# A change to a kernel

A Trainium2 kernel in Tile. Each change is traced through the code before it is run; then its result is given, and at the end why.

## The inputs

From the reference program:

~~~python
D_MODEL = 1024
BATCH = 1
SEQ = 512
DEPTH = 1
DEC_BATCH = 1
DEC_SEQ = 32
PAST_LEN = 128
CHUNK = 64
PLE_DIM = 256
M_HEADS = 4
M_INNER = 2 * D_MODEL
M_HD = M_INNER // M_HEADS
CONV_W = 4
H_EXPAND = 128
H_WIDTH = D_MODEL
H_HEADS = H_WIDTH // H_EXPAND
IN_SIZES = (M_INNER, M_INNER, M_INNER, M_HEADS, M_HEADS, H_WIDTH, H_WIDTH, H_WIDTH, H_WIDTH, D_MODEL, D_MODEL)
N_IN = 3 * M_INNER + 2 * M_HEADS + 4 * H_WIDTH + 2 * D_MODEL
EPS = 1e-6
kernel_name = 'mlstm_hgrn2_gated_stream_step'
_drawn_inputs = setup_inputs
def setup_inputs(seed: int = 0) -> dict:
    key = jax.random.key(seed)
    ks = jax.random.split(key, 32)
    nrm = lambda k, s, sc: jax.random.normal(k, s, jnp.float32) * sc
    return {
        'x_prompt': nrm(ks[0], (BATCH, SEQ, D_MODEL), 1.0),
        'x_sample': nrm(ks[1], (DEC_BATCH, DEC_SEQ, D_MODEL), 1.0),
        'state_conv': nrm(ks[2], (DEPTH, DEC_BATCH, CONV_W - 1, M_INNER), 1.0),
        'state_mlstm_C': nrm(ks[3], (DEPTH, DEC_BATCH, M_HEADS, M_HD, M_HD), 0.05),
        'state_mlstm_n': nrm(ks[4], (DEPTH, DEC_BATCH, M_HEADS, M_HD), 0.05),
        'state_mlstm_m': nrm(ks[5], (DEPTH, DEC_BATCH, M_HEADS), 1.0),
        'state_hgrn': nrm(ks[6], (DEPTH, DEC_BATCH, H_HEADS, H_EXPAND, H_EXPAND), 0.1),
        'p_prompt': nrm(ks[7], (DEPTH, BATCH, SEQ, PLE_DIM), 1.0),
        'p_sample': nrm(ks[8], (DEPTH, DEC_BATCH, DEC_SEQ, PLE_DIM), 1.0),
        'norm_g': 1.0 + nrm(ks[9], (DEPTH, D_MODEL), 0.1),
        'w_in': nrm(ks[10], (DEPTH, D_MODEL, N_IN), D_MODEL ** -0.5),
        'b_ig': nrm(ks[11], (DEPTH, M_HEADS), 0.1),
        'b_fg': jnp.linspace(3.0, 6.0, M_HEADS)[None, :] + nrm(ks[12], (DEPTH, M_HEADS), 0.1),
        'conv_w': nrm(ks[13], (DEPTH, CONV_W, M_INNER), CONV_W ** -0.5),
        'conv_b': nrm(ks[14], (DEPTH, M_INNER), 0.02),
        'w_qm': nrm(ks[15], (DEPTH, M_HEADS, M_HD, M_HD), M_HD ** -0.5),
        'w_km': nrm(ks[16], (DEPTH, M_HEADS, M_HD, M_HD), M_HD ** -0.5),
        'mnorm_g': 1.0 + nrm(ks[17], (DEPTH, M_INNER), 0.1),
        'm_skip': 1.0 + nrm(ks[18], (DEPTH, M_INNER), 0.1),
        'w_brm': nrm(ks[19], (DEPTH, M_INNER, D_MODEL), M_INNER ** -0.5),
        'hgrn_lb': nrm(ks[20], (DEPTH + 1, H_WIDTH), 0.1),
        'hnorm_g': 1.0 + nrm(ks[21], (DEPTH, H_WIDTH), 0.1),
        'w_brh': nrm(ks[22], (DEPTH, H_WIDTH, D_MODEL), H_WIDTH ** -0.5),
        'w_out': nrm(ks[23], (DEPTH, D_MODEL, D_MODEL), D_MODEL ** -0.5),
        'w_ple': nrm(ks[24], (DEPTH, PLE_DIM, D_MODEL), PLE_DIM ** -0.5),
        'w_pg': nrm(ks[25], (DEPTH, D_MODEL, D_MODEL), D_MODEL ** -0.5),
        'final_g': 1.0 + nrm(ks[26], (D_MODEL,), 0.1),
    }
def setup_inputs(seed=0):
    import zlib
    import numpy as np
    out = dict(_drawn_inputs(seed))
    spreads = {}
    factors = {'state_hgrn': 8.0, 'm_skip': 3.442}
    for name, (base, spread) in spreads.items():
        noise = np.random.default_rng([zlib.crc32(name.encode()), seed]).standard_normal(out[name].shape)
        drawn = base * np.exp(spread * noise) if base else spread * noise
        out[name] = __import__('jax').numpy.asarray(drawn.astype(out[name].dtype))
    for name, factor in factors.items():
        out[name] = (out[name] * factor).astype(out[name].dtype)
    return out
~~~

## The kernel

This version passes the check below. Parts that the changes do not touch are left out, as marked.

~~~python
from contextlib import ExitStack, nullcontext
import numpy as np
import concourse.bass as bass
import concourse.tile as tile
from concourse import mybir
from concourse._compat import with_exitstack
F32 = mybir.dt.float32
F32R = mybir.dt.float32r
I32 = mybir.dt.int32
U8 = mybir.dt.uint8
AF = mybir.ActivationFunctionType
ALU = mybir.AluOpType
# ... lines 13 to 20 left out
MH = 4
HD = 512
KH = HD // P
HH = 8
NB = NP // P
VW = HD + 4
VS = (slice(0, HD // 2), slice(HD // 2, VW))
VN = (HD // 2, VW - HD // 2)
VP = (HD // 2, 0)
# ... lines 30 to 77 left out
def hybrid_step(ctx: ExitStack, tc: tile.TileContext, a, o):
    nc = tc.nc
    V, S, G, PE = nc.vector, nc.scalar, nc.gpsimd, nc.tensor
    cp = ctx.enter_context(tc.tile_pool(name="cp", bufs=1))
    gp = ctx.enter_context(tc.tile_pool(name="gp", bufs=1))
    wp = ctx.enter_context(tc.tile_pool(name="wp", bufs=NPIECE))
    xp = ctx.enter_context(tc.tile_pool(name="xp", bufs=KD // 2))
    sp = ctx.enter_context(tc.tile_pool(name="sp", bufs=NSLOT))
    tp = ctx.enter_context(tc.tile_pool(name="tp", bufs=2))
# ... lines 87 to 98 left out
    pd = ctx.enter_context(tc.tile_pool(name="pd", bufs=4, space=bass.MemoryType.PSUM))
    def slot(name, dt=F32):
# ... lines 101 to 106 left out
        return tp.tile(shape, dt, tag=tag or name, name=name, bufs=bufs)
    def joined(pn):
        return pn.rearrange("p a b -> p (a b)")[:, VP[0] : VP[0] + VW]
    def two(ap):
        return ap.rearrange("p (a b) -> p a b", a=2)
    def phalves(name):
        return [pd.tile([P, 512], F32, tag="h", name=f"{name}{b}") for b in range(2)]
    def half(b):
        return slice(b * TH, (b + 1) * TH)
    def paux(name):
        return psum["a"].tile([P, 2, 512], F32, tag="a", name=name)
# ... lines 118 to 158 left out
    def split_piece(raw, name, cols=WP, chunk=WP, eng=V, at=0):
        hi = ring_piece("wh", name + "h", at)
        lo = ring_piece("wl", name + "l", at)
        for c in range(0, cols, chunk):
            c = slice(c, min(c + chunk, cols))
# ... lines 164 to 172 left out
    def pwide(name):
        t = paux(name)
        return [t[:, b] for b in range(2)]
    def dense(w, off, step, m, xs, name, pool=None):
        both = (pool or phalves)(name)
# ... lines 178 to 220 left out
    gv = vec[:MH, V_GV : V_GV + 3]
# ... lines 222 to 231 left out
    def rms_cols(acc, blocks, name, pc=None):
        pc = pc or paux(name + "pc")
# ... lines 234 to 256 left out
    def conv_parts(ub):
        return (
            ((ub[:, 3:35], slice(0, NS)), (ub[:, 38 : 38 + TH - NS], slice(NS, TH))),
            ((ub[:, 38 + TH - NS : 550], slice(0, TH)),),
# ... lines 261 to 270 left out
    def conv_scale(ub):
        for d, c in ((slice(3, 35), slice(0, NS)), (slice(38, 550), slice(NS, T))):
# ... lines 273 to 291 left out
    st8 = [dict(ub=[], cc=[], cs=[], vt=[], z=[]) for _ in range(MH)]
    cmask = cp.tile([P, P], F32, tag="cm", name="cmask")
# ... lines 294 to 311 left out
        u = tp.tile([P, T + NS], F32, tag="bc", name=f"xu{k}")[:, :T]
# ... lines 313 to 330 left out
    class One:
# ... lines 332 to 353 left out
        def run(self, i):
            def go(pump=None):
                if i == 0:
                    self.ps = phalves(f"d{self.unit}")
                halves = (slice(0, self.cut), slice(self.cut, T))
# ... lines 359 to 373 left out
    def plain(t):
        return t, tuple(((t[:, b * TH : (b + 1) * TH], slice(0, TH)),) for b in range(2))
    class Two:
# ... lines 377 to 444 left out
        def run(self, form, half, start, after):
            def go(pump=None):
                if form == "a11":
                    self.ps = phalves(f"d{self.unit}")
# ... lines 449 to 451 left out
                for k in range(KD // 2):
                    xh, xl = self.moving(form, k)
                    c = slice(k * P, (k + 1) * P)
# ... lines 455 to 528 left out
    class Pump:
        def __init__(self, todo, staged=False, src=a["w_in"]):
# ... lines 531 to 552 left out
            self.parts = [e.stages(b[2]) if staged and b[2] else None for *_, b, e in order]
# ... lines 554 to 563 left out
        def stage(self, n, upto):
            while self.made[n] < min(upto, len(self.order)):
# ... lines 566 to 568 left out
                self.parts[i][n](self.raw)
# ... lines 570 to 659 left out
    def fill(h):
# ... lines 661 to 685 left out
        if h + 1 < MH:
# ... lines 687 to 691 left out
    def stage_gates(fg, ig):
        e, bl, *rr, m, em = (slot(f"row{i}")[:MH, :T] for i in range(KD))
        lf = wl = e
        nm = m
        ct = tp.tile([P, T + NS], F32, tag="bc", name="rst")
        rst = ct[:MH, :T]
        ct = tp.tile([P, T + NS], F32, tag="bc", name="d0")
        d0 = ct[:MH, :T]
        S.activation(fg, fg, AF.Identity, bias=gv[:, 1:2])
# ... lines 701 to 703 left out
        S.activation(e, e, AF.Ln, bias=1.0)
# ... lines 705 to 718 left out
        mo = small("mo", [MH, 2])
        V.tensor_copy(mo[:, 0:1], em[:, T - 1 : T])
        V.tensor_copy(mo[:, 1:2], em[:, NS - 1 : NS])
        for i in range(1, NB):
            for b in range(NB - i):
                c = slice(NS + b * P, NS + (b + 1) * P)
                V.tensor_scalar(rr[i][:, c], rr[i - 1][:, c], ble(b + i - 1), None, ALU.add)
        wir = small("wir", [MH, NS], bufs=1)
        V.tensor_scalar(nm, m, -1.0, None, ALU.mult)
        yield
        S.activation(em, em, AF.Exp, scale=-1.0)
        S.activation(wir, nm[:, :NS], AF.Exp, bias=gv[:, 2:3])
        for b in range(NB):
            c = slice(NS + b * P, NS + (b + 1) * P)
            S.activation(wl[:, c], rr[NB - 1 - b][:, c], AF.Exp, bias=nm[:, T - 1 : T])
        S.activation(wl[:, :NS], rr[0][:, :NS], AF.Exp, bias=nm[:, NS - 1 : NS])
        nm_d = dr.tile([MH, T + NS], F32, name="nm_d")
        nc.scalar.dma_start(nm_d[:, :T], nm)
# ... lines 737 to 739 left out
        r3t = small("r3", [MH, 3, 3 * NS], bufs=1, tag="kws")
        for i, r in enumerate((rr[0], wl, em)):
            r3 = r3t[:, i]
            G.tensor_copy(
                r3.rearrange("p (o t) -> p o t", o=3), r[:, :NS].rearrange("p (o t) -> p o t", o=1).to_broadcast([MH, 3, NS])
# ... lines 745 to 747 left out
    def stage_cols(rr, wl, em, r3s):
        pc = paux("cols")
        srcs = [(rr[i], b) for i in range(NB) for b in range(NB - i)] + [(wl, b) for b in range(NB)] + [(em, b) for b in range(NB)]
        for i, (r, b) in enumerate(srcs):
            PE.transpose(pc[:, 0, 4 * i : 4 * i + 4], r[:, NS + b * P : NS + (b + 1) * P], ident[:MH, :MH])
        for i, r in enumerate(r3s):
            PE.transpose(pc[: 3 * NS, 1, 4 * i : 4 * i + 4], r, ident[:MH, :MH])
        col = cp.tile([P, 18, MH], F32, name="col")
        V.tensor_copy(col.rearrange("p a b -> p (a b)"), pc[:, 0, :72])
        cols = cp.tile([3 * NS, 3, MH], F32, name="cols")
# ... lines 758 to 764 left out
        bc = tp.tile([P, T + NS], F32, tag="bc", name=f"bc{h}")
# ... lines 766 to 782 left out
    def triple(src, name, after=None):
# ... lines 784 to 838 left out
    def stage_scores(h):
# ... lines 840 to 847 left out
        for j in range(NB):
            pn = paux(f"sc{h}{j}")
            n = NP - j * P
            for f in range(KH):
                for i, (x, y) in enumerate(((0, 0), (0, 1), (1, 0))):
                    PE.matmul(
                        pn[:, 0, :n],
# ... lines 855 to 859 left out
            with tc.high_priority():
                V.tensor_tensor(dj[j], pn[:, 0, :n], dj[j], ALU.mult)
# ... lines 862 to 869 left out
        pn = paux(f"scs{h}")
        for f in range(KH):
            PE.matmul(
                pn[: 3 * NS, 0, :NS],
# ... lines 874 to 879 left out
        V.tensor_tensor(ds, pn[: 3 * NS, 0, :NS], ds, ALU.mult)
# ... lines 881 to 884 left out
    def last_memory(h, f, kw, vv):
        co = slot(f"Co{h}{f}")
        for g in range(2):
            pn = pd.tile([P, 512], F32, tag="h", name=f"C{h}{f}{g}")
            v, n = VS[g], VN[g]
            for b in range(NB):
                for j, (x, y) in enumerate(((0, 0), (0, 1), (1, 0))):
                    PE.matmul(
                        pn[:, :n], kw[b][x][:, f * P : (f + 1) * P], vv[b][y][:, v],
# ... lines 894 to 897 left out
            S.copy(co[:, v], pn[:, :n])
            nc.sync.dma_start(o["Cp"][h, f, :, v], co[:, v])
    def memory(h, f, kw, vv, pool=paux):
        pn = pool(f"C{h}{f}")
        whole = None if isinstance(pn, list) else joined(pn)
        pn = [t[:, VP[g] : VP[g] + VN[g]] for g, t in enumerate(pn if whole is None else [pn[:, 0], pn[:, 1]])]
        for b in range(NB):
            for g in range(2):
                for j, (x, y) in enumerate(((0, 0), (0, 1), (1, 0))):
                    PE.matmul(
                        pn[g],
                        kw[b][x][:, f * P : (f + 1) * P],
                        vv[b][y][:, VS[g]],
# ... lines 911 to 915 left out
        co = (eslot if h < MH - 1 else slot)(f"Co{h}{f}")
        with tc.high_priority():
            if whole is not None:
                S.copy(co[:, :VW], whole)
            else:
                for g in range(2):
                    S.copy(co[:, VS[g]], pn[g])
        nc.sync.dma_start(o["Cp"][h, f], co[:, :VW])
        yield
    kv_d = dr.tile([2 * NB, 2, P, VW], F32, name="kv_d")
    def mchain(h, pump):
# ... lines 927 to 929 left out
        for b in range(NB):
            yield KTGAP[h > 0][b]
            pt = paux(f"kt{h}{b}")
# ... lines 933 to 946 left out
        pt = paux(f"kts{h}")
# ... lines 948 to 951 left out
        with tc.high_priority():
            S.mul(kws, pt[: 3 * NS, 0, :], wc)
            lo = slice(2 * NS, 3 * NS)
            V.scalar_tensor_tensor(kws[lo], pt[lo, 0, :], wc[lo], kws[lo].bitcast(F32), ALU.mult, ALU.subtract)
        c0 = [eslot(f"c0{h}{f}") for f in range(KH)]
        for f in range(KH):
            nc.sync.dma_start(c0[f][:, :VW], a["C0"][h, f])
        def old(f):
# ... lines 960 to 964 left out
            with tc.high_priority():
                S.copy(ch[:, :VW], c0[f][:, :VW])
                V.tensor_tensor(cl[:, :VW], c0[f][:, :VW], ch[:, :VW].bitcast(F32), ALU.subtract)
# ... lines 968 to 972 left out
        for b in range(NB):
            yield VTGAP[h][b]
            pt = paux(f"vt{h}{b}")
            for f in range(KH):
                PE.transpose(pt[:, 0, f * P : (f + 1) * P], vt[f][:, NS + b * P : NS + (b + 1) * P], ident)
            vh, vl = (slot(f"v{n}{h}{b}", F32R)[:, VA : VA + VW] for n in "hl")
# ... lines 979 to 981 left out
            G.tensor_copy(vh[:, HD:VW], one4)
            G.tensor_copy(vl[:, HD:VW], zero4)
            vv.append((vh, vl))
        yield VTGAP[h][NB]
        pt = paux(f"vts{h}")
        vsm, copied = triple(vt, "vsm", t["copied"])
        for f in range(KH):
            PE.transpose(pt[: 3 * NS, 0, f * P : (f + 1) * P], vsm[:, f], ident)
        vs = small("vs", [3 * NS, VW], F32R, bufs=1)
        with tc.high_priority():
            S.copy(vs[:, :HD], pt[: 3 * NS, 0, :])
        G.tensor_copy(vs[:, HD:VW], vone)
        lo = slice(NS, 2 * NS)
        with tc.high_priority():
            low = V.tensor_tensor(vs[lo, :HD], pt[lo, 0, :], vs[lo, :HD].bitcast(F32), ALU.subtract)
        if h == 0:
            with tc.issue_after(low.ins):
                for k in THEN:
                    xf[k] = xf_sums(k)
        yield 4
        olds = [old(0), old(1)]
        def new_memory(f, g):
            pn = pd.tile([P, 512], F32, tag="h", name=f"Cs{h}{f}{g}")
            v, n = VS[g], VN[g]
            PE.matmul(pn[:, :n], kws[:, f * P : (f + 1) * P], vs[:, v], start=True, stop=True)
            with tc.high_priority():
                V.scalar_tensor_tensor(c0[f][:, v], c0[f][:, v], wi[:, NS - 1 : NS], pn[:, :n], ALU.mult, ALU.add)
            if g:
                nc.sync.dma_start(o["Cs"][h, f], c0[f][:, :VW])
        parts = [(f, g) for f in range(KH) for g in range(2)]
        if h == MH - 1:
            for b in range(NB):
                for i in range(2):
                    nc.sync.dma_start(kv_d[b, i, :, :HD], kw[b][i][:, :HD].bitcast(F32))
                    nc.sync.dma_start(kv_d[NB + b, i, :, :VW], vv[b][i][:, :VW].bitcast(F32))
        else:
            for f in range(KH):
                for _ in memory(h, f, kw, vv):
                    pass
                new_memory(*parts.pop(0))
        st, dss, qw = (t[k] for k in ("st", "dss", "qw"))
        stt = small("stat", [P, NB + 1, 2])
        den = small("den", [P, NB + 1])
        emc = small("emc", [P, NB + 1])
        V.memset(stt[:, NB, :], 1.0)
        V.memset(den[:, NB : NB + 1], 1.0)
        V.memset(emc[:, NB : NB + 1], 1.0)
        V.tensor_copy(emc[:, :NB], col[:, 14:18, h])
        V.tensor_copy(emc[:NS, NB : NB + 1], cols[:NS, 2, h : h + 1])
        def numbers(i, p, y):
            bs = small("bs", [P, 6])
            V.bn_stats(bs[:p], y[:p, :HD])
            V.bn_aggr(stt[:p, i, :], bs[:p])
            V.tensor_copy(den[:p, i : i + 1], y[:p, HD : HD + 1])
        yb = []
        olds += [old(2), old(3)]
        def sample():
            pn = paux(f"nm{h}{NB}")
            for f in range(KH):
                ch, cl = olds[f]
                last = f == KH - 1
                for g in range(2):
                    v, d = VS[g], slice(VP[g], VP[g] + VN[g])
                    if last:
                        PE.matmul(pn[:NS, g, d], dss, vs[:, v], start=False, stop=False)
                    for x, m in ((1, 1), (0, 2)) if last else ((0, 2), (1, 1)):
                        PE.matmul(
                            pn[: m * NS, g, d],
                            qw[:, f, :m].rearrange("p o t -> p (o t)"),
                            (ch, cl)[x][:, v],
                            start=(f == 0 and x == 0),
                            stop=(last and x == 0),
                        )
            ysm = slot(f"y{h}{NB}")
            G.memset(ysm[:, :HD], 0.0)
            with tc.high_priority():
                S.copy(ysm[:NS, :VW], joined(pn)[:NS])
                yl = slot(f"yl{h}")
                S.copy(yl[:NS, :VW], joined(pn)[NS : 2 * NS])
                V.tensor_tensor(ysm[:NS, :VW], ysm[:NS, :VW], yl[:NS, :VW], ALU.add)
                numbers(NB, NS, ysm)
            return ysm
# ... lines 1064 to 1085 stand in the diff
        n5 = NB + 1
        with tc.high_priority():
            V.scalar_tensor_tensor(den, den, -1.0, den, ALU.mult, ALU.max)
            V.tensor_tensor(den, den, emc, ALU.max)
            V.reciprocal(den, den)
            vr, rs = small("vr", [P, n5]), small("rs", [P, n5])
            V.tensor_tensor(vr, stt[:, :, 1], den, ALU.mult)
            V.tensor_tensor(vr, vr, den, ALU.mult)
            V.tensor_scalar(vr, vr, EPS, None, ALU.add)
            rsqrt(rs, vr, P, n5)
            V.tensor_tensor(rs, rs, den, ALU.mult)
            mrs = small("mrs", [P, n5], bufs=1)
            V.scalar_tensor_tensor(mrs, stt[:, :, 0], -1.0, rs, ALU.mult, ALU.mult)
            for i in range(n5):
                p = P if i < NB else NS
                y = yb[i][:p, :HD]
                if i % 2:
                    S.activation(y, y, AF.Identity, scale=rs[:p, i : i + 1], bias=mrs[:p, i : i + 1])
                else:
                    V.tensor_scalar(y, y, stt[:p, i, 0:1], rs[:p, i : i + 1], ALU.subtract, ALU.mult)
        hs = []
        for f in range(KH):
            yield max(GAPS[h] if f == 0 else 1, pump.when["z", f] - pump.done)
            ft = h * KH + f
            pt = paux(f"yt{ft}")
            for b in range(NB):
                PE.transpose(pt[:, 0, b * P : (b + 1) * P], yb[b][:, f * P : (f + 1) * P], ident)
            PE.transpose(pt[:, 1, :P], yb[NB][:, f * P : (f + 1) * P], ident)
            c, (z, act) = t["cc"][f], t["z"][f]
            with tc.issue_after(act.ins):
                S.mul(c[:, :T], c[:, :T], vcol(V_SK + ft))
            g = vcol(V_MG + ft)
            V.scalar_tensor_tensor(c[:, NS:T], pt[:, 0, :], g, c[:, NS:T], ALU.mult, ALU.add)
            V.scalar_tensor_tensor(c[:, :NS], pt[:, 1, :NS], g, c[:, :NS], ALU.mult, ALU.add)
            V.tensor_tensor(c[:, :T], c[:, :T], z[:, :T], ALU.mult)
            hs.append(split(c[:, :T], f"hm{ft}"))
        t["hs"] = hs
    def stage_br(h):
        hs = st8[h]["hs"]
        for u in range(4):
            w = weight(a["w_brm"][h, u], f"wbm{h}{u}", at=in_slots)
            for f in range(2):
                y = eslot(f"y{h}{u}{f}")[:, :T]
                if h:
                    nc.sync.dma_start(y, ya_d[u * 2 + f])
                acc = dense(w, f * P, 256, P, hs, f"ya{h}{u}{f}")
                for b in range(2):
                    if h == 0:
                        S.copy(y[:, half(b)], acc[b])
                    else:
                        V.tensor_tensor(y[:, half(b)], acc[b], y[:, half(b)], ALU.add)
                nc.sync.dma_start(ya_d[u * 2 + f], y)
            if h + 1 < MH and len(st8[h + 1]["cc"]) < KH:
                conv(h + 1)
        st8[h].clear()
        return made[f"wbm{h}31"][1]
    lb, lc = cp.tile([P, HH], F32, name="lb"), cp.tile([P, HH], F32, name="lc")
    def hgrn_bounds(decayed, masked):
        l0, l1 = vec[:, V_LB : V_LB + HH], vec[:, V_LB + HH : V_LB + 2 * HH]
        lm, le = small("lbm", [P, HH], bufs=1), small("lbe", [P, 2, HH], bufs=1)
        with tc.issue_after(masked.ins):
            V.tensor_tensor(lm, l0, l1, ALU.max)
            V.tensor_tensor(le[:, 0, :], l0, lm, ALU.subtract)
            V.tensor_tensor(le[:, 1, :], l1, lm, ALU.subtract)
        with tc.issue_after(decayed.ins):
            S.activation(le, le, AF.Exp)
        def rest():
            V.tensor_tensor(lm, le[:, 0, :], le[:, 1, :], ALU.add)
            V.reciprocal(lm, lm)
            V.tensor_tensor(lb, le[:, 0, :], lm, ALU.mult)
            V.tensor_tensor(lc, le[:, 1, :], lm, ALU.mult)
        return rest
    def level_masks():
        lmask = masks()
        sxt = tp.tile([P, T + NS], F32, tag="bc", name="sxt")[:, :P]
        nc.sync.dma_start(sxt, a["sxt"])
        G.memset(lmask[:, :, P:], 0.0)
        for i, c in enumerate(LEVELS):
            V.tensor_scalar(lmask[:, i, :P], sxt, float(c), None, ALU.is_ge)
            V.tensor_scalar(lmask[:NS, i, P:], sxt[:NS, :NS], float(c), None, ALU.is_ge)
        quads = tp.tile([P, TH], F32, tag="half", name="quads", bufs=3)[:, : 2 * NS].rearrange("p (a t) -> p a t", a=2)
        for r in range(4):
            q = slice(r * NS, (r + 1) * NS)
# ... lines 1169 to 1181 left out
    with tc.manual_schedule(engines={mybir.EngineType.Activation, mybir.EngineType.DVE, mybir.EngineType.PE}):
        warm = small("warm", [P, P], bufs=1, tag="vsm")
        V.memset(warm, 0.0)
        wps = paux("warm")
        for _ in range(WARM):
            PE.matmul(wps[:, 0, :P], warm, warm, start=True, stop=True)
        acc = [phalves("u0"), phalves("u1")]
        pc = paux("r0pc")
        u2 = paux("u2")
# ... lines 1191 to 1224 left out
        acc.append(phalves("u3"))
        steps(acc[3], w3, range(U3AT))
        pb = paux("r0pb")
# ... lines 1228 to 1250 left out
        gp = phalves("gates")
        steps(gp, wg, range(KD), 0, 36, 36)
        fg = slot("fg")[:MH, :T]
        ig = slot("ig")[:MH, :T]
# ... lines 1255 to 1309 left out
        with tc.issue_after(tails[1].ins), tc.issue_after(tails[2].ins):
            G.tensor_tensor(fg, fg, rb[:MH, :T], ALU.mult)
            G.tensor_tensor(ig, ig, rb[:MH, :T], ALU.mult)
# ... lines 1313 to 1346 left out
    chunks = ((slice(P, 2 * P), 1, 0), (slice(0, P), 0, 0), (slice(HB, HB + P), 0, 1), (slice(HB + P, T), 1, 1))
    csmp, wide = slice(NA, HB), slice(NA, NA + P)
    hs = [dict() for _ in range(HH)]
    gbs, yas = [None] * KD, [None] * KD
    def units():
# ... lines 1352 to 1366 left out
        def turned(t):
            return t, (
                ((t[:, HB - 1 : HB - 1 - TH : -1], slice(0, TH)),),
                ((t[:, HB - 1 - TH :: -1], slice(0, HB - TH)), (t[:, HB:T], slice(HB - TH, TH))),
# ... lines 1371 to 1402 left out
    with tc.manual_schedule(engines={mybir.EngineType.PE}):
        for h in range(MH):
# ... lines 1405 to 1425 left out
            if h < MH - 1:
# ... lines 1427 to 1432 left out
    anti = cp.tile([P, P], F32, tag="cm", name="anti")
    pick(anti, ALU.not_equal, 1 - P, 1, 1, 0.0, 1.0)
    ats = [tp.tile([P, NA + P], F32, tag="bc", name=f"at{i}") for i in range(2)]
    aas = tp.tile([P, 2, 2, P], F32, tag="kws", name="aas", bufs=1)
    kits = [small(f"kit{i}", [P, 2, P], tag="qw") for i in range(2)]
    kmos = tp.tile([P, 4, P], F32, tag="vs", name="kmos", bufs=1)
# ... lines 1439 to 1450 left out
    def chain(h):
# ... lines 1452 to 1464 left out
        for li, c in enumerate(LEVELS):
# ... lines 1466 to 1471 left out
            if li == 0:
                yield STEPS[li] - PDGAP
                advance(h, 0)
                pn = pone(f"pd{h}0"), pone(f"pd{h}1")
                for j in range(2):
                    for b in range(2):
                        x = slice(j * HB + b * P, j * HB + (b + 1) * P)
                        PE.matmul(pn[j][:, b * P : (b + 1) * P], kk[:, x], q0[:, x], start=True, stop=True)
                S.copy(at[:, :NA], pn[0][:, :NA])
                aa = aas[:, h % 2]
                V.tensor_tensor(
                    aa,
                    pn[1][:, :NA].rearrange("p (b t) -> p b t", b=2),
# ... lines 1485 to 1494 left out
            pn = pone(f"pl{h}{c}")
            if smp and not last:
                snapshot(li)
            if last:
                ps = pn[:, HB : HB + 5 * NS]
                PE.matmul(ps, early_k, early_q, start=True, stop=True)
            for b in range(2):
                PE.matmul(
                    pn[:, b * P : (b + 1) * P],
# ... lines 1504 to 1508 left out
            if last:
                PE.matmul(pn[:, NA:HB], kk[:, wide], qq[:, csmp], start=True, stop=True)
# ... lines 1511 to 1533 left out
            with tc.high_priority():
                if last:
                    V.copy_predicated(at[:NS, NA:HB], lmask[:NS, 0, P:], ps[:NS, NS : 2 * NS])
                    V.copy_predicated(at[:, NA:HB], lmask[:, li, P:], pn[:, NA:HB])
                V.copy_predicated(blocks2(at[:, :NA]), twice(lmask[:, li, :P]), blocks2(pn[:, :NA]))
# ... lines 1539 to 1558 left out
    def tail(h):
        tf, kk, qq, ii, at, aa, told, tsmp = (hs[h][k] for k in ("tf", "kk", "qq", "ii", "at", "aa", "told", "tsmp"))
        kt, it = kk[:, :NP], ii[:, :NP]
        kts, its = kits[h % 2][:, 0], kits[h % 2][:, 1]
# ... lines 1563 to 1583 left out
        for b in range(NB):
            c = slice(b * P, (b + 1) * P)
# ... lines 1586 to 1604 left out
        for b, (c, i, j) in enumerate(chunks):
            d = slice(b * P, (b + 1) * P)
# ... lines 1607 to 1657 left out
    with tc.manual_schedule(engines={mybir.EngineType.PE}):
        pump = Pump(list(hgrn), staged=True)
        stage_br(MH - 1)
# ... lines 1661 to 1710 left out
    for k in range(KD // 2):
        for f in (k, k + KD // 2):
# ... lines 1713 to 1719 left out
            c = one if f == k else slice(0, T)
# ... lines 1721 to 1740 left out
    kw, vv = xs[:NB], [tuple(x[:, VL : VL + VW] for x in t) for t in xs[NB:]]
    blocks = ((0, P), (P, P), (2 * P, TH - 2 * P))
    def pg_unit(b, f):
        c = slice(b * TH, (b + 1) * TH)
# ... lines 1745 to 1760 left out
    def norm_bcast(b, r):
        pb = paux(f"r1pb{b}")
# ... lines 1763 to 1765 left out
    def norm_out(b, pb):
        c = slice(b * TH, (b + 1) * TH)
# ... lines 1768 to 1771 left out
    def memories():
        for f in range(KH):
            if f < KH - 1:
                yield from memory(MH - 1, f, kw, vv, phalves)
            else:
                yield from last_memory(MH - 1, f, kw, vv)
    def reload(n):
# ... lines 1779 to 1781 left out
        else:
            nc.sync.dma_start(vv[b][i][:, :VW].bitcast(F32), kv_d[NB + b, i, :, :VW])
# ... lines 1784 to 1811 left out
def kernel(**inputs):
# ... lines 1813 to 1823 left out
    gv[:MH] = np.stack([x["b_ig"][0], x["b_fg"][0], x["state_mlstm_m"][0, 0]], axis=1)
# ... lines 1825 to 1831 left out
    c0 = np.zeros((MH, HD, VW), np.float32)
    c0[:, :, :HD] = x["state_mlstm_C"][0, 0].transpose(0, 2, 1)
    c0[:, :, HD] = x["state_mlstm_n"][0, 0]
    arrays = {
# ... lines 1836 to 1842 left out
        "w_qm": np.stack([_units(x["w_qm"][0, h], 256) for h in range(MH)]),
        "w_km": np.stack([_units(x["w_km"][0, h], 256) for h in range(MH)]),
        "w_brm": np.stack([_units(x["w_brm"][0, h * HD : (h + 1) * HD], 256) for h in range(MH)]),
# ... lines 1846 to 1849 left out
        "C0": c0.reshape(MH, KH, P, VW),
# ... lines 1851 to 1853 left out
    outs = {
        "y": (KD, P, T),
        "u": (P, 16, 2, 3),
        "m": (MH, 2),
        "Cp": (MH, KH, P, VW),
        "Cs": (MH, KH, P, VW),
# ... lines 1860 to 1872 left out
    for i, (c, s) in enumerate((("Cp", "Sp"), ("Cs", "Ss"))):
        ct = g[c].reshape(MH, HD, VW)
# ... lines 1875 to 1882 left out
~~~

## The check

Each version is built for the chip and then run in the instruction-level simulator with its race detector on. The run must end, and the outputs must be finite and agree with the reference within bounds. A version can fail by a data race, a semaphore race, a deadlock, NaN or inf, wrong values, a read of memory that it has not written, or a refusal by the build. The simulator fills memory that was never written with NaN and refuses most reads of bytes that still belong to an earlier tile. Tile gives a tile its slot at its first write; tiles of one tag take their slots in the order in which the code first writes them, while other ready work may be reordered; a deadlock over slots is found when the kernel is built. The race detector takes semaphore waits and drains, with what follows from them, as order. Queue order serves between TensorE's matmuls and transposes, except in the row-tile case below; on another engine it does not order a compute instruction's write after an earlier compute instruction's read, whatever the distance. It also counts as data races, when nothing orders them, two engines on one PSUM bank and 32-partition quadrant, reads included; two matmuls from different row tiles of one tiling mode into one bank and quadrant; and two Pool instructions in which different Q7 cores both read or both write the same 16 partitions, the cores being counted from each operand's start partition. A wait on an engine's compute instruction covers its earlier compute instructions. Most reads of SBUF or PSUM bytes last written under another tensor's name are refused, padding included.

## Change 1, to the kernel above

~~~diff
--- before.py
+++ after.py
@@ -1064,22 +1064,30 @@
         for i in range(NB):
             if i == NB - 1:
                 ysm = sample()
-            pn = paux(f"nm{h}{i}")
+            if i == 1:
+                pn, d = phalves(f"nm{h}{i}"), [slice(0, n) for n in VN]
+            else:
+                pn = paux(f"nm{h}{i}")
+                pn, whole, d = [pn[:, 0], pn[:, 1]], joined(pn), [slice(VP[g], VP[g] + VN[g]) for g in range(2)]
             for j in range(i + 1):
                 for g in range(2):
                     for q, (x, y) in enumerate(((0, 0), (0, 1), (1, 0))):
                         PE.matmul(
-                            pn[:, g, VP[g] : VP[g] + VN[g]],
+                            pn[g][:, d[g]],
                             st[j][x][:, (i - j) * P : (i - j + 1) * P],
                             vv[j][y][:, VS[g]],
                             start=(j == 0 and q == 0),
                             stop=(j == i and q == 2),
                         )
-                if parts and i and (h == MH - 1 or i > 1):
+                if parts and i:
                     new_memory(*parts.pop(0))
             y = slot(f"y{h}{i}")
             with tc.high_priority():
-                S.copy(y[:, :VW], joined(pn))
+                if i == 1:
+                    for g in range(2):
+                        S.copy(y[:, VS[g]], pn[g][:, d[g]])
+                else:
+                    S.copy(y[:, :VW], whole)
                 numbers(i, P, y)
             yb.append(y)
         yb.append(ysm)
~~~

### Trace

1. The diff, in order.
 - Allocation hunk: at `i == 1`, `pn` becomes two one-bank tiles from `phalves` (pool `pd`, tag "h", `bufs=4`) with `d = [slice(0, n) for n in VN]`. For other `i` it stays a two-bank `paux` tile (tag "a"), with `pn`, `whole` and `d` prepared as views.
 - Matmul hunk: the destination becomes `pn[g][:, d[g]]`.
 - `new_memory` hunk: the guard `(h == MH - 1 or i > 1)` is dropped, so heads 0 to 2 also pop parts at `i == 1`. Each pop takes one "h" tile.
 - Evacuation hunk: at `i == 1`, two ScalarE copies by half; otherwise one copy from `whole`.

2. Shapes. `HD = 512`, `VW = 516`, `VS = (0:256, 256:516)`, `VN = (256, 260)`, `VP = (256, 0)`.
 - At `i == 1` the outputs are 256 and 260 fp32 columns, 1024 and 1040 bytes, each inside one 2 KiB bank.
 - The moving operand `vv[j][y][:, VS[g]]` has 256 and 260 columns, so widths match.
 - For other `i`, `pn[:, 0]` with 256:512 and `pn[:, 1]` with 0:260 are the old addresses, and `joined(pn)` is called before `pn` is rebound to the list. Those trips are the same as before.

3. Does the copy at `i == 1` fill every byte read later? `S.copy(y[:, VS[g]], pn[g][:, d[g]])` writes columns 0:256 and 256:516. `numbers` reads `y[:p, :HD]` and column `HD`, and the transposes read below `HD`. All are covered under the same name. ScalarE may read PSUM and write SBUF.

4. Accumulation flags. With `i == 1` each half has six matmuls: `start` at j=0, q=0 and `stop` at j=1, q=2. Each half owns its own bank, so one group's start cannot clear the other's written bits. The `new_memory` matmul between j=0 and j=1 goes to a different live tile, hence another bank; the Trainium skill's PSUM page makes the cleared zone that one bank by quadrants. Values are safe.

5. Does moving the pops alter which state is read? `NB` is 4 (`col[:, 14:18, h]` fills `NB` columns) and `KH` is 4, so `parts` has 8 entries.
 - For h<3, four are popped in the `memory` loop: (0,0) to (1,1). Left: (2,0), (2,1), (3,0), (3,1).
 - Formerly i=2 took three and i=3 one. Now i=1 takes two (j=0, 1) and i=2 takes two.
 - For h=3 the counts stay 2, 3, 3.
 - `new_memory` overwrites `c0[f]`. The splits that read it come from `old(2)`, `old(3)`, called before the loop at `olds += [old(2), old(3)]`. Tile then orders the in-place update after those reads. `sample` uses `ch, cl`, not `c0`. No stale state results.

6. Names. `sample` assigns its own `d` and `pn`, as `new_memory` does its own `pn`, so rebinding in the outer loop does not leak into them. `whole` is set on every trip that reads it (i = 0, 2, 3).

7. Slots of tag "h". Question: how many are live at once at `i == 1`? The pool has `bufs=4`. Trip i=1, j=0:
 - g=0 first writes `nm{h}1` half 0, one slot.
 - g=1 first writes half 1, a second slot.
 - `new_memory` then first writes `Cs{h}{f}{g}`, a third.
 
 The two halves cannot be freed yet: their j=1 matmuls and then the copies come after. The `Cs` tile is freed by its VectorE `scalar_tensor_tensor`, so it may be reused at j=1. The chain alone needs three slots at the least, and four allow that.

8. Who else holds "h" slots then? `mchain` is a generator that yields step counts, and the `Pump` runs projection work between its yields; `pump.when["z", f] - pump.done` counts in those steps. A unit opens with `if i == 0: self.ps = phalves(f"d{self.unit}")`, or `if form == "a11": self.ps = phalves(...)` in `Two`. It keeps `self.ps` over its later steps, since `run(self, i)` and `run(self, form, half, start, after)` yield one closure each. An open unit thus holds up to two "h" slots across a yield.

9. The last yield before the loop is `yield 4`. From there to `yield max(GAPS[h] ...)` there is no yield, so no pump step is issued in between. If a unit is open after those four steps, its two slots stay held throughout the loop. The count at i=1, j=0 is then 2 (open unit) + 2 (`nm{h}1` halves) = 4, and `Cs` asks for a fifth.

10. Can that fifth request be met?
 - The unit's slots are freed only after its remaining matmuls, which the code issues after the next yield.
 - The `nm{h}1` halves are freed only after the j=1 matmuls and the copies.
 - Both groups stand behind the `new_memory` matmul on TensorE. Could the scheduler pull them ahead? The heads run under `with tc.manual_schedule(engines={mybir.EngineType.PE})`, which keeps TensorE in written order.
 
 So the `Cs` matmul waits for slots whose release needs matmuls behind it. That is a cycle, found when the kernel is built.

11. Why did the earlier code escape? There `nm{h}1` sat in tag "a", and `new_memory` needed one "h" slot at a time beside an open unit's two, so with one unit open at most three were needed. `memory(h, f, kw, vv)` uses its default `paux` for h<3, so it added none.

12. Is a unit certainly open at `yield 4`? The gap tables `KTGAP` and `VTGAP`, the step count per unit and the `Pump` body are left out, so this is not settled by printed lines. All four heads reach i=1 with `parts` non-empty (4, 4, 4 and 8 left), so escape needs a unit boundary, or a unit holding fewer slots, at this point in every head. With several steps per unit and separate gap tables per head, four boundaries in a row look unlikely. Had every head ended on a boundary, the finished unit's tiles would be drained by other engines and step 7's count would fit.

13. Races. The split copies read two banks that TensorE has finished with, and Tile places the semaphores. DMAs of `c0` to `o["Cs"]` still follow the `g == 1` update. Nothing new is unordered.

14. Weighing. Shapes, flags, values and ordering close on printed lines. What remains is slot demand: four "h" slots held by an open projection unit plus `nm{h}1`, with `new_memory` asking for a fifth ahead of everything that would free one. The most probable outcome is a slot deadlock reported at build; a pass requires the hidden gaps to land on unit boundaries in all heads.

Verdict before the run: it deadlocks (chance of passing: 27 in 100).

### Result

The version deadlocked.

~~~text
DeadlockException: Deadlock detected!
Tile stat_6226 (needed by I-6229, InstMemset from kernel.py::1026) is waiting for a slot of tag 'stat' (without tag= or offset=, a tile's tag is its name) of pool 'tp' (bufs=2); all of that tag's slots are held by stat_2012, stat_4093.
Tile den_6227 (needed by I-6230, InstMemset from kernel.py::1027) is waiting for a slot of tag 'den' (without tag= or offset=, a tile's tag is its name) of pool 'tp' (bufs=2); all of that tag's slots are held by den_2013, den_4094.
Tile emc_6228 (needed by I-6231, InstMemset from kernel.py::1028) is waiting for a slot of tag 'emc' (without tag= or offset=, a tile's tag is its name) of pool 'tp' (bufs=2); all of that tag's slots are held by emc_2014, emc_4095.
Tile anti_8770 (needed by I-8771, InstMemset from kernel.py::203) is waiting for a slot of tag 'cm' of pool 'cp' (bufs=1); all of that tag's slots are held by cmask_120.
Tile rms_s_15951 (needed by I-15952, InstMemset from kernel.py::236) is waiting for a slot of tag 'rms_s' (without tag= or offset=, a tile's tag is its name) of pool 'tp' (bufs=1); all of that tag's slots are held by rms_s_15646.
Tile vs_3918 (needed by I-3920, InstTensorCopy from kernel.py::993) is waiting for a slot of tag 'vs' (without tag= or offset=, a tile's tag is its name) of pool 'tp' (bufs=1); all of that tag's slots are held by vs_1787.
Tile ws34h_2283 (needed by I-2285, InstTensorCopy from kernel.py::164) is waiting for a slot of tag 'wh' of pool 'wp' (bufs=6); all of that tag's slots are held by wa114h_2192, wa124h_2210, wi350h_1716, wi351h_1847, ws14h_2255, ws24h_2234.
Tile Cs020_2049 (needed by I-2050, InstMatmult from kernel.py::1006) is waiting for a slot of tag 'h' of pool 'pd' (bufs=4); all of that tag's slots are held by d350_1866, d351_1867, nm010_2041, nm011_2042.
Tile bc2_5091 (needed by I-5092, InstDMACopy from kernel.py::766) is waiting for a slot of tag 'bc' of pool 'tp' (bufs=2); all of that tag's slots are held by bc1_2958, sxt_2920.
[cut]
~~~

## Trying a fix

Step 9 found this fault. The message's `Cs020_2049`, wanted by I-2050 at line 1006, is its fifth request in tag 'h' (bufs=4): `d350_1866` and `d351_1867` are the open unit, `nm010_2041` and `nm011_2042` the halves. The two pops must precede the halves' first writes, in every head.

~~~diff
--- before.py
+++ after.py
@@ -1066,4 +1066,6 @@
                 ysm = sample()
             if i == 1:
+                for _ in range(2):
+                    new_memory(*parts.pop(0))
                 pn, d = phalves(f"nm{h}{i}"), [slice(0, n) for n in VN]
             else:
@@ -1080,5 +1082,5 @@
                             stop=(j == i and q == 2),
                         )
-                if parts and i:
+                if parts and i > 1:
                     new_memory(*parts.pop(0))
             y = slot(f"y{h}{i}")
~~~

Each `Cs` tile now finds a slot beside the open unit's two, and its VectorE update frees it without later matmuls. The halves then take the other two. Heads 0 to 2 pop 2 and 2 parts, head 3 pops 2, 3 and 3, so none is lost. At i=2 `Cs` must wait for the copies into `y`; a hidden shortage of `slot` tiles there, or of those for `old(2)`, is the remaining risk. Chance of passing: 80 in 100.

The patched version deadlocked.

~~~text
DeadlockException: Deadlock detected!
Tile anti_8770 (needed by I-8771, InstMemset from kernel.py::203) is waiting for a slot of tag 'cm' of pool 'cp' (bufs=1); all of that tag's slots are held by cmask_120.
Tile rms_s_15951 (needed by I-15952, InstMemset from kernel.py::236) is waiting for a slot of tag 'rms_s' (without tag= or offset=, a tile's tag is its name) of pool 'tp' (bufs=1); all of that tag's slots are held by rms_s_15646.
Tile emc_8259 (needed by I-8262, InstMemset from kernel.py::1028) is waiting for a slot of tag 'emc' (without tag= or offset=, a tile's tag is its name) of pool 'tp' (bufs=2); all of that tag's slots are held by emc_4095, emc_6228.
[cut]
~~~

### A second try, on top of the first

The first fault is gone: head 0 releases `emc_2014`, which the first message listed as held. Another shows. `emc_8259` (line 1028), head 3's, waits for `emc_4095` and `emc_6228`, of heads 1 and 2, so head 1 stops before its last use of `emc`. The waits of `anti_8770` and `rms_s_15951` are later work behind it; the line that names the stopped matmul is cut. Likely three tag 'h' slots are held there. The old loop needed only one slot in turn for `Cs`, but `phalves` at `i == 1` with `g` inside `j` opens both halves before either is complete. The repair must let one slot suffice: finish half 0 over both `j`, so that its copy can release it, then write half 1.

~~~diff
--- before.py
+++ after.py
@@ -1072,15 +1072,17 @@
                 pn = paux(f"nm{h}{i}")
                 pn, whole, d = [pn[:, 0], pn[:, 1]], joined(pn), [slice(VP[g], VP[g] + VN[g]) for g in range(2)]
-            for j in range(i + 1):
-                for g in range(2):
-                    for q, (x, y) in enumerate(((0, 0), (0, 1), (1, 0))):
-                        PE.matmul(
-                            pn[g][:, d[g]],
-                            st[j][x][:, (i - j) * P : (i - j + 1) * P],
-                            vv[j][y][:, VS[g]],
-                            start=(j == 0 and q == 0),
-                            stop=(j == i and q == 2),
-                        )
-                if parts and i > 1:
+            order = [(j, g) for j in range(i + 1) for g in range(2)]
+            if i == 1:
+                order = [(j, g) for g in range(2) for j in range(i + 1)]
+            for j, g in order:
+                for q, (x, y) in enumerate(((0, 0), (0, 1), (1, 0))):
+                    PE.matmul(
+                        pn[g][:, d[g]],
+                        st[j][x][:, (i - j) * P : (i - j + 1) * P],
+                        vv[j][y][:, VS[g]],
+                        start=(j == 0 and q == 0),
+                        stop=(j == i and q == 2),
+                    )
+                if parts and g and i > 1:
                     new_memory(*parts.pop(0))
             y = slot(f"y{h}{i}")
~~~

With one free 'h' slot, half 0 completes, is copied into `y` and makes room for half 1; each half still sees six matmuls in order with one start and one stop. Pops for `i > 1` stay one per `j`. The halves now depend earlier on a slot for `y`. If head 1 is short of that slot, or of one behind the `old(2)` splits, rather than of PSUM, the deadlock stays; the cut message leaves this open. Chance of passing: 42 in 100.

The patched version passed the check.

The pass confirms that the two hunks together remove both deadlocks, with no run on a chip; they cure them and keep the early pops and `phalves`. Given up are pops between the j trips and the halves' interleaving at `i == 1`. The second hunk was not run alone. Three held slots in head 1 was a guess at left-out lines, which the pass fits but does not show. "The two pops must precede the halves' first writes" is too strong: pops after the halves' copies would also avoid that cycle.

## Why change 1 failed

The deciding rule comes from the code's `bufs=4` and the first message: a tile that needs a slot waits until a holder is released, and where the remaining matmuls of every holder stand behind the waiting one on manually scheduled TensorE, none is ever released.

Before the change the numerator was a `paux` tile of tag "a". In tag "h" the printed lines show only the open unit and one `Cs` tile in turn at this point, and each `Cs` tile was freed by its own VectorE update.

The second deadlock follows, as far as the runs bear it out, from the same rule at a smaller margin. Two accumulators in tiles of their own, whose matmuls are interleaved, are both open until the last trip, so they need two slots at once. Written one after the other, they can pass through a single slot, because the first is complete and can be copied out before the second is first written. Which tiles held the slots in head 1 is not printed, so that count is likely, not shown.

On a chip. The build stops while the instructions are being ordered, so no program exists and nothing reaches a chip.

The trace in hindsight. The forecast was right. Steps 7 to 10 decided it and hold. Steps 8 to 12 rested partly on left-out lines, the `Pump` body and the gap tables; the message settles step 12's doubt, since unit 35 was open in head 0. Step 5's recount holds too: head 0 keeps four parts and (2,0) goes first.

The trace weighed one count for all heads. In the first try's run head 0 released its `emc` tile and head 1 did not, so passing the loop in one head did not settle the next. If three slots were already held in head 1, as the second try guessed, step 11's "at most three were needed" is too low there; the printed lines do not settle it.

To carry over. When a tile is moved to another pool tag, or a request for a slot is moved into the lifetime of other tiles of its tag, count every tile of the tag live at that point, including those an interleaved generator's open work holds across a yield, against `bufs`. Make that count for each head. Where a request finds no free slot, some holder must be releasable without work that is ordered behind the request; completing accumulators one after the other is one way to lower the count.
